# A change to a kernel

A Trainium2 kernel in raw Bass. Each change is traced through the code before it is run; then its result is given, and at the end why.

## The inputs

From the reference program:

~~~python
D_MODEL = 1024
BATCH = 1
SEQ = 256
DEPTH = 1
HG_HEADS = 8
HG_KEY_DIM = 128
HG_VAL_DIM = D_MODEL // HG_HEADS
HG_KEY = HG_HEADS * HG_KEY_DIM
HG_VAL = HG_HEADS * HG_VAL_DIM
HG_CHUNK = 64
SG_GROUPS = 8
SG_GROUP_DIM = 64
SG_WIDTH = SG_GROUPS * SG_GROUP_DIM
SG_CHUNK = 128
FFN_HIDDEN = ((8 * D_MODEL // 3 + 255) // 256) * 256
PLE_DIM = 256
EPS = 1e-6
IN_SPLITS = (HG_KEY, HG_KEY, HG_KEY, HG_VAL, HG_VAL, SG_WIDTH, SG_WIDTH, D_MODEL, D_MODEL)
N_IN = HG_KEY * 3 + HG_VAL * 2 + SG_WIDTH * 2 + D_MODEL * 2
DEPTH_2 = 2
N_MIXERS = 2
FOURIER_GROUPS = 4
FOURIER_GROUP_DIM = D_MODEL // FOURIER_GROUPS
RET_HEADS = 4
RET_QK_DIM = D_MODEL // RET_HEADS
RET_V_DIM = 2 * RET_QK_DIM
RET_CHUNK = 128
ROPE_BASE = 10000.0
D_FF = -(-8 * D_MODEL // (3 * 256)) * 256
_drawn_inputs = setup_inputs
def setup_inputs(seed=0):
    out = dict(first_inputs(seed))
    for name, value in second_inputs(seed + 1).items():
        if name != "x":
            out[name + "_2"] = value
    return out
def setup_inputs(seed=0):
    import zlib
    import numpy as np
    out = dict(_drawn_inputs(seed))
    spreads = {}
    factors = {'sg_b': 2.684,
     'sg_ln_b': 5.742,
     'b_ada_2': 6.359,
     'norm_mix_g_2': 8.0,
     'norm_ffn_g_2': 8.0,
     'final_norm_g_2': 2.824,
     'b_ada_final_2': 4.281}
    for name, (base, spread) in spreads.items():
        noise = np.random.default_rng([zlib.crc32(name.encode()), seed]).standard_normal(out[name].shape)
        drawn = base * np.exp(spread * noise) if base else spread * noise
        out[name] = __import__('jax').numpy.asarray(drawn.astype(out[name].dtype))
    for name, factor in factors.items():
        out[name] = (out[name] * factor).astype(out[name].dtype)
    return out
~~~

## The kernel

This version passes the check below. Parts that the changes do not touch are left out, as marked.

~~~python
from contextlib import ExitStack
import concourse.bass as bass
from concourse import mybir
F32 = mybir.dt.float32
F32R = mybir.dt.float32r
U8 = mybir.dt.uint8
ALU = mybir.AluOpType
ACT = mybir.ActivationFunctionType
AX = mybir.AxisListType
P = 128
S = 256
TT = S // P
D = 1024
KT = D // P
# ... lines 15 to 18 left out
RH = 4
RV = 512
# ... lines 21 to 25 left out
GROUPS = FT // 2
# ... lines 27 to 31 left out
W0 = {}
NW = 0
for _name, _n in STAGES:
    W0[_name] = NW
    NW += _n
FIRST = 2
NADA = 56
# ... lines 39 to 66 left out
def plan_psum():
# ... lines 68 to 75 left out
    jobs, release, split, counts, splits, k = {}, [], {}, {}, 0, 0
    table = [("norm0", 4, "norm"), ("sgu", 2, "sgu_read"), ("pa", 16, "p_copied"),
# ... lines 78 to 84 left out
             ("norm4", 4, "norm"), ("sc", 4, "sc_read"), ("rows2", 2, "row_copied"),
             ("av", 8, "av_read"), ("ty", 8, "split"), ("norm5", 4, "norm"),
             ("h2", GROUPS, "split"), ("rows3", 2, "row_copied"), ("norm6", 4, "fin_read")]
    for name, n, kind in table:
        jobs[name] = k
        for _ in range(n):
# ... lines 91 to 97 stand in the diff
                counts[sem] = counts.get(sem, 0) + 1
                release.append((sem, counts[sem]))
            k += 1
    return use, jobs, release, split
USE, JOB, RELEASE, SPLIT = plan_psum()
def tile_job(name, t):
    return JOB["norm2b"] if name == "norm2" and t else JOB[name] + 2 * t
RQ = {}
NRQ = 0
for _name, _n in [("norm0", 2), ("ln", 2), ("pva", 2), ("pvb", 2), ("mix", 4), ("ffn", 2),
                  ("norm2", 2), ("norm3", 2), ("norm4", 2), ("av", 8), ("norm5", 2), ("norm6", 2)]:
    RQ[_name] = NRQ
# ... lines 110 to 113 left out
def program(nc, stream, x, pT, cols, rows, sg_wT, masks, ident, dft, rot, decay, outT):
    with ExitStack() as ctx:
# ... lines 116 to 121 left out
        ht = [sb("ht_hi", 96, [P, KT, S], F32R), sb("ht_lo", 104, [P, KT, S], F32R)]
        gt = [sb("gt_hi", 112, [P, FT, S], F32R), sb("gt_lo", 134, [P, FT, S], F32R)]
        xres = sb("xres", 156, [P, TT, D])
        xn = sb("xn", 164, [P, TT, D])
        idn = sb("idn", 172, [P, P])
        ones = sb("ones", 172.5, [P, P])
        col = sb("col", 173, [P, NCOL])
        mod = sb("mod", 173.875, [P, 112])
        moda = sb("moda", 174.375, [P, 5, 8])
        lbt = sb("lbt", 174.75, [P, 5, 16])
        expo = sb("expo", 175.125, [P, 4])
        st = sb("st", 175.25, [P, NRQ, 3, 4])
# ... lines 134 to 136 left out
        hb = sb("hb", 181.25, [P, 2, 512])
# ... lines 138 to 159 left out
        on = sb("on", 92, [P, TT, 512])
# ... lines 161 to 180 left out
        outb = sb("outb", 185.25, [P, 4, 512])
        pair = [ctx.enter_context(nc.psum_tensor(f"pair{i}", [P, 2, 512], F32)) for i in range(2)]
        tp = [ctx.enter_context(nc.psum_tensor(f"tp{i}", [P, 512], F32)) for i in range(2)]
        warm = ctx.enter_context(nc.psum_tensor("warm", [P, 512], F32))
        sems = {}
        def sem(name):
            if name not in sems:
                sems[name] = ctx.enter_context(nc.semaphore(name))
            return sems[name]
# ... lines 190 to 194 left out
        evac = [sem("evac0"), sem("evac1")]
        tp_done = sem("tp_done")
# ... lines 197 to 202 stand in the diff
        rstd_done = sem("rstd_done")
        xn_done = sem("xn_done")
        x_ready = sem("x_ready")
        x_in = [sem("x_in0"), sem("x_in1")]
        small_in = sem("small_in")
# ... lines 208 to 241 left out
        def colv(name, i, n=1):
            return col[:, COLS[name] + i:COLS[name] + i + n]
        def at_least(eng, s, value):
            if value > 0:
                eng.wait_ge(s, value)
# ... lines 247 to 250 left out
        def _(sp):
            sp.dma_start(xres[:, 0, :], x[:, 0, :]).then_inc(x_in[0], 16)
            sp.dma_start(idn[:], ident).then_inc(small_in, 16)
            sp.dma_start(col[:], cols).then_inc(small_in, 16)
            sp.dma_start(raw[:, 0, :], stream[0]).then_inc(landed[0], 16)
            sp.dma_start(xres[:, 1, :], x[:, 1, :]).then_inc(x_in[1], 16)
            for n in range(1, RAW):
                sp.dma_start(raw[:, n, :], stream[n]).then_inc(landed[n], 16)
            for n in range(RAW, NRAW):
                sp.wait_ge(raw_done, n + 1 - RAW)
# ... lines 261 to 267 stand in the diff
        @block.gpsimd
        def _(pool):
# ... lines 270 to 273 left out
            def rsqrt(q, n=1, w=1):
                for r in range(q, q + n):
                    pool.wait_ge(ms_done, r + 1)
                    g.tensor_tensor(st[:, r, 2, 0:w], st[:, r, 1, 0:w], expo[:, 0:w], ALU.pow).then_inc(rstd_done, 1)
# ... lines 278 to 316 left out
        def _(pe):
# ... lines 318 to 325 left out
            def claim(k):
                if k >= 2:
                    name, value = RELEASE[k - 2]
                    pe.wait_ge(sem(name), value)
# ... lines 330 to 357 left out
            def turned_head(w, use, norm, split):
                wait_split(split, 2)
                for c in range(4):
                    wait_chunk(w + c)
                    if c % 2 == 0:
                        claim_pair(use + c // 2)
                    wide_part(w + c, use + c // 2, c % 2, 0)
                    if c == 2:
                        norm()
                wait_split(split, 4)
                for c in range(4):
                    wide_part(w + c, use + c // 2, c % 2, 1)
            def outer(w, n, use, src, k0=0, before={}, after={}):
                m = max(0, n - 4)
                order = [(c, t) for c in range(m) for t in range(TT)] + [(c, t) for t in range(TT) for c in range(m, n)]
                for c, t in order:
# ... lines 374 to 379 left out
                    for half in range(2):
                        for k in range(2):
                            for m, (a, b) in enumerate([(1, 0), (0, 0), (0, 1)]):
                                mm = pe.matmul(pair[(use + t) % 2][:, half, :], src(a, k0 + 2 * c + k, t),
# ... lines 384 to 386 left out
                    if t == TT - 1:
                        mm.then_inc(w_used, 1)
                    elif c == n - 1:
                        mm.then_inc(half_ready, 1)
# ... lines 391 to 394 left out
            def turn(k, srcs):
                claim(k)
                for n, a in enumerate(srcs):
                    mm = pe.transpose(tp[k % 2][:, n * P:(n + 1) * P], a, idn[:])
                mm.then_inc(tp_done, 1)
            def turn_tile(name, src, t, ready, n):
                def go():
                    pe.wait_ge(ready, n)
                    for half in range(2):
# ... lines 404 to 409 stand in the diff
                pe.wait_ge(dg_done, n_done)
                for half in range(2):
                    k = JOB[name] + half
                    claim(k)
                    pe.matmul(tp[k % 2][:], ones[:], dg[:, 4 * half:4 * half + 4, :].rearrange("p a b -> p (a b)"),
                              start=True, stop=True).then_inc(tp_done, 1)
# ... lines 416 to 418 left out
            def ffn(name, jobs, norm, split):
                turned_head(W0[name], USE[name], norm, split)
                hidden(name, jobs, 0)
                for j in range(FIRST, GROUPS):
                    wide(W0[name] + 2 * j, USE[name] + j)
                    hidden(name, jobs, j - 1)
            def down(name, jobs, after):
                outer(W0[name], GROUPS, USE[name], tiles(gt),
                      before={(0, 0): lambda: wait_split(jobs, GROUPS - 2),
                              (GROUPS - 2, 0): lambda: wait_split(jobs, GROUPS - 1),
                              (GROUPS - 1, 0): lambda: wait_split(jobs, GROUPS)},
                      after={(0, 1): lambda: hidden(name.replace("down", "ffn"), jobs, GROUPS - 1), **after})
            def levels(half, name):
                job = JOB["pa" if half == 0 else "pb"]
                for lv in range(8):
# ... lines 434 to 437 left out
                    for s in range(2):
                        k = job + 2 * lv + s
                        claim(k)
                        for hd in range(HH):
                            mm = pe.matmul(tp[k % 2][:, hd * P:(hd + 1) * P], sk[:, hd, s * P:(s + 1) * P],
                                           sq[:, hd, s * P:(s + 1) * P], start=True, stop=True)
                        mm.then_inc(tp_done, 1)
            def across(half):
# ... lines 446 to 448 left out
                for s in range(2):
# ... lines 450 to 452 left out
                    for hd in range(HH):
                        mm = pe.matmul(tp[k % 2][:, hd * P:(hd + 1) * P], ks[:, hd, s * P:(s + 1) * P],
                                       qs[:, hd, (1 - s) * P:(2 - s) * P], start=True, stop=True)
                    mm.then_inc(tp_done, 1)
            def values(half):
                pe.wait_ge(sem("p_copied"), 16 * half + 16)
                pe.wait_ge(sem("off_copied"), 2 * half + 2)
                for t in range(TT):
                    k = JOB["pva" if half == 0 else "pvb"] + t
                    claim(k)
                    for hd in range(HH):
                        for s in range(2):
                            mm = pe.matmul(tp[k % 2][:, hd * P:(hd + 1) * P], at[:, s, hd, t * P:(t + 1) * P],
                                           vv[:, s, (HH * half + hd) * P:(HH * half + hd + 1) * P],
                                           start=(s == 0), stop=(s == 1))
                    mm.then_inc(tp_done, 1)
            pe.wait_ge(consts, 1)
# ... lines 470 to 477 stand in the diff
                    if name == "ba" and c == 0:
                        pe.wait_ge(ln_done, 2)
                        pe.wait_ge(sgu_in, 48)
                        for t in range(TT):
                            k = JOB["sgu"] + t
                            claim(k)
                            for gr in range(8):
                                mm = pe.matmul(tp[k % 2][:, gr * 64:(gr + 1) * 64], sgw[:, gr, :],
                                               vg[:, t, gr * 64:(gr + 1) * 64], start=True, stop=True)
                            mm.then_inc(tp_done, 1)
# ... lines 488 to 502 left out
            outer(W0["wb"], 2, USE["wb"], lambda part, k, t: bt[part][:, t, k * P:(k + 1) * P],
                  after={(1, 0): lambda: across(1), (0, 1): lambda: values(1)})
            turn_tile("ta", zg, 0, a_out, 3)()
            outer(W0["wa"], 4, USE["wa"], tiles(gt),
                  before={(0, 0): lambda: wait_split("ta", 2), (0, 1): lambda: wait_split("ta", 4)},
                  after={(1, 0): turn_tile("ta", zg, 1, a_out, 4),
                         (0, 1): turn_tile("tm", ga, 0, merged, 1)})
# ... lines 510 to 517 stand in the diff
                  after={(0, 0): turn_tile("tx", xres, 0, x_ready, 3)})
# ... lines 519 to 525 stand in the diff
                for gr in range(4):
                    k = JOB["dft1b" if t else "dft1"] + gr
                    claim(k)
                    for d in range(2):
                        for n, (a, b) in enumerate(passes(ht, cs)):
                            mm = pe.matmul(tp[k % 2][:], a[:, 2 * gr + d, t * P:(t + 1) * P], b[:, d, 0:512],
                                           start=(d == 0 and n == 0), stop=(d == 1 and n == 2))
# ... lines 533 to 539 stand in the diff
                k = JOB["dft2"] + gr
                claim(k)
                for m in range(2):
                    for n, (t, part) in enumerate([(0, 0), (0, 1), (1, 0), (1, 1)]):
                        for o, (a, b) in enumerate(passes(tt, cs)):
                            mm = pe.matmul(tp[k % 2][:, m * S:(m + 1) * S],
                                           a[:, t, gr, part * S + m * P:part * S + (m + 1) * P],
                                           b[:, t, 2 * part * S:(2 * part + 1) * S],
                                           start=(n == 0 and o == 0), stop=(n == 3 and o == 2))
# ... lines 549 to 559 stand in the diff
            for c in range(4):
                wide_chunk(W0["rvb"] + c, USE["rvb"] + c // 2, c % 2)
                if c == 1:
                    pe.wait_ge(rot_done, 4)
                if c:
                    for hd in ((), (0,), (1, 2), (3,))[c]:
                        k = JOB["sc"] + hd
                        claim(k)
                        for s in range(2):
                            for d in range(2):
                                mm = pe.matmul(tp[k % 2][:, s * S:(s + 1) * S], kr[:, hd, d, s * P:(s + 1) * P],
                                               qr[:, hd, d, :], start=(d == 0), stop=(d == 1))
                        mm.then_inc(tp_done, 1)
            gate_rows("rows2", 3, dgb)
            def turn_head(hd):
                pe.wait_ge(y_done, hd + 1)
                for t in range(TT):
                    turn(JOB["ty"] + 2 * hd + t, [gg[:, t, (4 * hd + k) * P:(4 * hd + k + 1) * P] for k in range(4)])
            for c in range(8):
                wide_chunk(W0["rg"] + c, USE["rg"] + c // 2, c % 2)
                if c == 0:
                    wait_evac(pe, USE["rvb"])
                    wait_evac(pe, USE["rvb"] + 1)
                    pe.wait_ge(sem("sc_read"), RH)
                if c < RH:
                    for t in range(TT):
                        k = JOB["av"] + 2 * c + t
                        claim(k)
                        for s in range(2):
                            mm = pe.matmul(tp[k % 2][:], ar[:, c, s, t * P:(t + 1) * P], vr[:, s, c * RV:(c + 1) * RV],
                                           start=(s == 0), stop=(s == 1))
                        mm.then_inc(tp_done, 1)
                elif c > RH:
                    turn_head(c - RH - 1)
# ... lines 594 to 604 stand in the diff
            def split_hi(w):
                if w >= NW:
                    return
                n = AT_RAW["w", w]
                at_least(act, landed[n % RAW], 16 * (n // RAW + 1))
                if w >= WS:
                    at_least(act, w_used, w - WS + 1)
                sc.activation(w_hi[:, w % WS, :], raw[:, n % RAW, :], ACT.Copy).then_inc(hi_done, 1)
            def tick(w):
                split_hi(w + WS)
            def pair_ready(w):
                at_least(act, w_used, w + 1)
            def evacuate(dst, use, func, scale=1.0, last=True):
                ins = sc.activation(dst, pair[use % 2][:], func, scale=scale)
                if last:
                    ins.then_inc(evac[use % 2], 1)
            def hi(k, dst, src=None):
                if src is None:
                    at_least(act, tp_done, k + 1)
                    src = tp[k % 2][:]
                sc.activation(dst, src, ACT.Copy).then_inc(t_hi, 1)
# ... lines 626 to 638 stand in the diff
                else:
                    pair_ready(w)
                sc.activation(xn[:, t, :].rearrange("p (a b) -> p a b", a=2), pair[(use + t) % 2][:], ACT.Square,
                              accum_out=st[:, q, 0, 0:1]).then_inc(ss_done, 1)
            def turned(k, dst, q, t):
                hi(k, dst[0][:, 4 * q:4 * q + 4, t * P:(t + 1) * P], _four(tp[k % 2][:], k))
# ... lines 645 to 647 left out
            def _four(a, k):
                act.wait_ge(tp_done, k + 1)
                return a.rearrange("p (k s) -> p k s", k=4)
            def stage_level(half, lv):
                if lv == 0:
                    if half:
                        act.wait_ge(tp_done, JOB["pa"] + 16)
                    act.wait_ge(evac[USE["qa" if half == 0 else "qb"] % 2], USE["qa" if half == 0 else "qb"] // 2 + 1)
                    sc.activation(sq[:], qf[:], ACT.Copy).then_inc(hg_staged, 1)
# ... lines 657 to 674 left out
            def value_squares(half):
                for t in range(TT):
# ... lines 677 to 680 left out
                    sc.activation(osq[:, t, :], tp[k % 2][:], ACT.Square).then_inc(pv_sq, 1)
# ... lines 682 to 684 left out
            def ffn(name, jobs):
                w, use = W0[name], USE[name]
                for j in range(GROUPS):
                    pair_ready(w + 2 * j + 1)
                    if j >= 2:
                        act.wait_ge(tp_done, JOB[jobs] + j - 1)
                    sc.activation(prod[:, j % 2, :, :], pair[(use + j) % 2][:, :, 0:256], ACT.Silu).then_inc(silu_done, 1)
                    if j:
                        hidden_his(jobs, j - 1)
                    tick(w + 2 * j)
                    tick(w + 2 * j + 1)
            def _two(a, k):
                act.wait_ge(tp_done, k + 1)
                return a.rearrange("p (a b) -> p a b", a=2)
            def gate_rows(name, row):
                for half in range(2):
                    k = JOB[name] + half
                    act.wait_ge(tp_done, k + 1)
# ... lines 703 to 716 stand in the diff
            pair_ready(1)
            evacuate(u[:], USE["zu"], ACT.Gelu)
# ... lines 719 to 723 left out
            def head_gates(half):
                q, f, b = ("qa", "fa", "ba") if half == 0 else ("qb", "fb", "bb")
                tick(W0[q])
                if half:
                    act.wait_ge(tp_done, JOB["offa"] + 2)
# ... lines 729 to 731 left out
                sc.activation(qf[:], pair[USE[q] % 2][:].rearrange(as4, b=2), ACT.Silu).then_inc(evac[USE[q] % 2], 1)
# ... lines 733 to 739 left out
                sc.activation(kf[:], pair[USE[f] % 2][:].rearrange(as4, b=2), ACT.Sigmoid, scale=-1.0).then_inc(evac[USE[f] % 2], 1)
                tick(W0[f] + 1)
                tick(W0[b])
                if half:
                    for t in range(TT):
                        hi(JOB["tb"] + t, bt[0][:, t, :])
                pair_ready(W0[b] + 1)
# ... lines 747 to 761 stand in the diff
                    if lv % 2 == 1:
                        pair_ready(w)
                        dst, func = plan[lv // 2]
                        use = USE[name0] + lv // 2
                        evacuate(dst, use, func)
# ... lines 767 to 786 left out
            turned_tile("tm", ht, 1)
            w = W0["wout"]
            for t in range(TT):
                post_squares(RQ["mix"] + 2 * t, t, w + 3, USE["wout"], 3)
# ... lines 791 to 799 stand in the diff
            for c in range(GROUPS - 4):
                tick(w + c)
                if c == 0:
                    hidden_his("h0", GROUPS - 1)
                    act.wait_ge(p_in, 16)
                    sc.activation(pt[0][:], praw[:], ACT.Copy).then_inc(pt_hi, 1)
# ... lines 806 to 825 left out
            sc.activation(cs[0][:], csr[:], ACT.Copy).then_inc(cs_hi, 1)
# ... lines 827 to 830 left out
            for t in range(TT):
# ... lines 832 to 835 left out
                sc.activation(gsig[:, t, :].rearrange("p (a b) -> p a b", a=2), pair[(USE["pleg"] + t) % 2][:],
                              ACT.Sigmoid).then_inc(evac[(USE["pleg"] + t) % 2], 1)
                if t:
                    dft_his("dft1", 0, (0, 1))
                norm_squares(RQ["norm2"] + t, t, 5 + t)
# ... lines 841 to 847 stand in the diff
            for gr in range(4):
                k = JOB["dft2"] + gr
# ... lines 850 to 856 stand in the diff
                    gate_rows("rows1", grow[1])
# ... lines 858 to 864 stand in the diff
                pair_ready(W0[name] + 2 * c + 1)
                evacuate(vr[:, :, gr * RV:(gr + 1) * RV], USE[name] + c, ACT.Copy)
                tick(W0[name] + 2 * c + 1)
            values("rva", 0)
            values("rva", 1)
# ... lines 870 to 887 left out
                tick(W0["rg"] + 2 * gr + 1)
            tick(W0["ro"])
# ... lines 890 to 896 stand in the diff
                    gate_rows("rows3", grow[1])
                tick(w)
                if w == W0["down2"]:
# ... lines 900 to 905 stand in the diff
            steps = [0]
            def link(ins):
                steps[0] += 1
                ins.then_inc(step, 1)
# ... lines 910 to 921 left out
            def ada(a):
                n = AT_RAW["a", a]
                dve.wait_ge(landed[n % RAW], 16 * (n // RAW + 1))
                for half in range(2):
                    src = raw[:, n % RAW, half * D:(half + 1) * D]
                    ins = v.scalar_tensor_tensor(out=src, in0=src, scalar=1.0, in1=crow[:], op0=ALU.mult, op1=ALU.mult,
                                                 accum_out=mod[:, 2 * a + half:2 * a + half + 1])
                ins.then_inc(raw_done, 1)
            def tick(w):
                split_lo(w + WS)
                if w in ADA_STATIC:
                    ada(ADA_STATIC[w])
# ... lines 934 to 938 left out
            def mean_square(q):
                dve.wait_ge(ss_done, SS[q])
                v.tensor_scalar(st[:, q, 1, 0:1], st[:, q, 0, 0:1], 1.0 / D, EPS, ALU.mult, ALU.add).then_inc(ms_done, 1)
                dve.wait_ge(rstd_done, q + 1)
            def two(a):
                return a.rearrange("p (a b) -> p a b", a=2)
            def norm(q, t, before=None):
# ... lines 946 to 973 stand in the diff
            def turned(k, dst, hi32, q, t):
                where = (slice(None), slice(4 * q, 4 * q + 4), slice(t * P, (t + 1) * P))
                lo(k, dst[1][where], hi32[where], tp[k % 2][:].rearrange("p (k s) -> p k s", k=4))
            def turned_tile(name, dst, hi32, t):
                for q in range(2):
                    turned(JOB[name] + 2 * t + q, dst, hi32, q, t)
            def post(q, t, use, row):
                mean_square(q)
                p = (use + t) % 2
                v.scalar_tensor_tensor(out=two(xn[:, t, :]), in0=pair[p][:], scalar=st[:, q, 2, 0:1], in1=two(row),
                                       op0=ALU.mult, op1=ALU.mult).then_inc(evac[p], 1)
                wait_evac(dve, use + t)
                v.tensor_tensor(xres[:, t, :], xres[:, t, :], xn[:, t, :], ALU.add).then_inc(x_ready, 1)
            def gated_post(t, use, w, halves, row, rows):
# ... lines 988 to 990 left out
                v.tensor_tensor(two(xn[:, t, :]), pair[p][:], two(row), ALU.mult).then_inc(evac[p], 1)
                wait_evac(dve, use + t)
                v.tensor_tensor(xres[:, t, :], xres[:, t, :], xn[:, t, :], ALU.add).then_inc(x_ready, 1)
            def mod_columns(a, b, used):
                dve.wait_ge(raw_done, AT_RAW["a", used - 1] + 1)
                link(v.tensor_tensor(mod[:, a:b], mod[:, a:b], colv("b_ada", a, b - a), ALU.add))
            def mod_scale(n, at_col, gain):
                link(v.scalar_tensor_tensor(out=moda[:, n, :], in0=mod[:, at_col:at_col + 8], scalar=1.0, in1=gain,
                                            op0=ALU.add, op1=ALU.mult))
            def gate_diagonals(at_col, read=None, dg=dg):
                if read is not None:
                    dve.wait_ge(tp_done, read)
                for m in range(KT):
                    ins = v.tensor_scalar(dg[:, m, :], idn[:], mod[:, at_col + m:at_col + m + 1], None, ALU.mult)
# ... lines 1005 to 1008 left out
            def ffn(name, jobs):
                w, use = W0[name], USE[name]
                for j in range(GROUPS):
                    dve.wait_ge(silu_done, GROUPS * int(name[-1]) + j + 1)
                    v.tensor_tensor(prod[:, j % 2, :, :], prod[:, j % 2, :, :], pair[(use + j) % 2][:, :, 256:512],
                                    ALU.mult).then_inc(evac[(use + j) % 2], 1)
                    if j:
                        hidden_los(jobs, j - 1)
                    if j >= FIRST:
                        ada(ADA_AT[w + 2 * j - 1])
                    tick(w + 2 * j)
                    tick(w + 2 * j + 1)
# ... lines 1021 to 1076 left out
            def take_scores(half, lv):
                for s in range(2):
                    k = JOB["pa" if half == 0 else "pb"] + 2 * lv + s
                    dve.wait_ge(tp_done, k + 1)
# ... lines 1081 to 1083 left out
                    v.copy_predicated(at[:, s, :, s * P:(s + 1) * P], msk[:, lv:lv + 1, :].to_broadcast([P, HH, P]),
                                      tp[k % 2][:].rearrange("p (a b) -> p a b", a=HH)).then_inc(sem("p_copied"), 1)
            def head_outputs(half):
                q = RQ["pva" if half == 0 else "pvb"]
                for t in range(TT):
                    dve.wait_ge(pv_sq, 2 * half + t + 1)
                    link(v.tensor_reduce(st[:, q + t, 0, :], osq[:, t, :].rearrange("p (a b) -> p a b", a=HH), AX.X, ALU.add))
                    v.tensor_scalar(st[:, q + t, 1, :], st[:, q + t, 0, :], 1.0 / P, EPS, ALU.mult, ALU.add).then_inc(ms_done, 1)
                for t in range(TT):
# ... lines 1093 to 1095 left out
                    v.tensor_tensor(on[:, t, :].rearrange("p (a b) -> p a b", a=HH),
                                    tp[k % 2][:].rearrange("p (a b) -> p a b", a=HH),
                                    st[:, q + t, 2, :].unsqueeze(2).to_broadcast([P, HH, P]), ALU.mult).then_inc(sem("pv_read"), 1)
                dve.wait_ge(zg_done, half + 1)
                for t in range(TT):
# ... lines 1101 to 1108 stand in the diff
            norm(RQ["norm0"] + 1, 1)
            split_lo(2)
            split_lo(3)
            norm_jobs("norm0", 1, colv("mix_pre", 0, 8))
            gamma = colv("gamma", 0, 16)
# ... lines 1114 to 1174 left out
            def merge(t):
                ready(USE["wa"], t, W0["wa"] + 3, 2)
                p = (USE["wa"] + t) % 2
                v.tensor_tensor(two(ga[:, t, :]), two(ga[:, t, :]), pair[p][:], ALU.mult).then_inc(evac[p], 1)
                wait_evac(dve, USE["wa"] + t)
                v.tensor_tensor(ga[:, t, :], ga[:, t, :], gb[:, t, :], ALU.add).then_inc(merged, 1)
# ... lines 1181 to 1194 left out
            turned_tile("tm", ht, ht32, 1)
            dve.wait_ge(prow_in, 16)
            w = W0["wout"]
# ... lines 1198 to 1209 stand in the diff
            for c in range(GROUPS - 4):
                tick(w + c)
                if c == 0:
                    hidden_los("h0", GROUPS - 1)
                    mod_columns(0, 24, 18)
# ... lines 1215 to 1234 left out
            for t in range(TT):
# ... lines 1236 to 1239 left out
                v.tensor_tensor(xres[:, t, :], xres[:, t, :], xn[:, t, :], ALU.add).then_inc(x_ready, 1)
# ... lines 1241 to 1249 left out
            for gr in range(4):
                k = JOB["dft2"] + gr
                lo(k, ht[1][:, 2 * gr:2 * gr + 2, :], ht32[:, 2 * gr:2 * gr + 2, :], tp[k % 2][:].rearrange("p (a b) -> p a b", a=2))
                if gr != 2:
                    tick(w - 2 + (gr + 1) // 2)
# ... lines 1255 to 1266 stand in the diff
                tick(w)
                norm_jobs(name, 1, scale, shift)
            boundary(W0["fo"] + 3, USE["fo"], 7, grow[0][:], 2, RQ["norm3"], "norm3", moda[:, 1, :], mod[:, 24:32])
            ffn("ffn1", "h1")
            for w in range(W0["down1"], W0["down1"] + GROUPS - 4):
# ... lines 1272 to 1282 left out
            for n, name in enumerate(("rq", "rk")):
                dst = qr if n == 0 else kr
# ... lines 1285 to 1352 left out
            ffn("ffn2", "h2")
            tick(W0["down2"])
            hidden_los("h2", GROUPS - 1)
            mod_columns(88, 96, 53)
# ... lines 1357 to 1369 stand in the diff
    from concourse.bass_utils import run_bass_kernel_spmd
    def get(name):
        return np.ascontiguousarray(inputs[name])
# ... lines 1373 to 1390 left out
    ri, fi, fo = get("w_ret_in_2")[0], get("w_ffn_in_2"), get("w_ffn_out_2")
# ... lines 1392 to 1402 left out
    for half, h in enumerate("ab"):
# ... lines 1404 to 1409 left out
    def columns(a):
        return a.reshape(-1, P).T
# ... lines 1412 to 1447 left out
        args.append(nc.dram_tensor(name, a.shape, mybir.dt.from_np(a.dtype), kind="ExternalInput").ap())
# ... lines 1449 to 1452 left out
~~~

## The check

Each version is built for the chip and then run in the instruction-level simulator with its race detector on. The run must end, and the outputs must be finite and agree with the reference within bounds. A version can fail by a data race, a semaphore race, a deadlock, NaN or inf, wrong values, a read of memory that it has not written, or a refusal by the build. The simulator fills memory that was never written with NaN and refuses most reads of bytes that still belong to an earlier tile.

## Change 1, to the kernel above

~~~diff
--- before.py
+++ after.py
@@ -91,7 +91,9 @@
             if kind in ("norm", "split"):
                 split[k] = splits
                 splits += 1
-            sem = {"norm": "norm_read", "split": "lo_done"}.get(kind, kind)
+            half = (k - jobs[name]) % 2
+            sem = {"norm": ("norm_read", "norm_act")[half], "fin_read": ("fin_read", "fin_act")[half],
+                   "split": "lo_done"}.get(kind, kind)
             if kind == "split":
                 release.append((sem, splits))
             else:
@@ -197,6 +199,7 @@
         t_hi = sem("t_hi")
         lo_done = sem("lo_done")
         norm_read = sem("norm_read")
+        norm_act = sem("norm_act")
         crow_in = sem("crow_in")
         ss_done = sem("ss_done")
         ms_done = sem("ms_done")
@@ -261,7 +264,7 @@
                 sp.dma_start(raw[:, n % RAW, :], stream[n]).then_inc(landed[n % RAW], 16)
             for j in range(4):
                 t, half = j // 2, j % 2
-                sp.wait_ge(sem("fin_read"), j + 1)
+                sp.wait_ge(sem("fin_act" if half else "fin_read"), t + 1)
                 dst = outT[4 * half:4 * half + 4, :, t * P:(t + 1) * P].rearrange("k p s -> p k s")
                 sp.dma_start(dst, outb[:, j, :].rearrange("p (k s) -> p k s", k=4)).then_inc(out_done, 16)
             sp.wait_ge(out_done, 64)
@@ -404,6 +407,18 @@
                         turn(tile_job(name, t) + half,
                              [src[:, t, (4 * half + k) * P:(4 * half + k + 1) * P] for k in range(4)])
                 return go
+            def norm_tile(name, t, n):
+                def go():
+                    pe.wait_ge(xn_done, n)
+                    for half in range(2):
+                        k = tile_job(name, t) + half
+                        claim(k)
+                        for f in range(4):
+                            mm = pe.matmul(tp[k % 2][:, f * P:(f + 1) * P],
+                                           xres[:, t, (4 * half + f) * P:(4 * half + f + 1) * P], xn[:, t, 0:P],
+                                           start=True, stop=True)
+                        mm.then_inc(tp_done, 1)
+                return go
             def wait_split(name, n):
                 pe.wait_ge(lo_done, SPLIT[JOB[name]] + n)
             def gate_rows(name, n_done, dg=dg):
@@ -470,8 +485,8 @@
             for n in range(WARM):
                 pe.matmul(warm[:, 384:512], ones[:], ones[:], start=(n == 0), stop=(n == WARM - 1))
             pe.wait_ge(small_in, 32)
-            turn_tile("norm0", xn, 0, xn_done, 1)()
-            turned_head(W0["zu"], USE["zu"], turn_tile("norm0", xn, 1, xn_done, 2), "norm0")
+            norm_tile("norm0", 0, 1)()
+            turned_head(W0["zu"], USE["zu"], norm_tile("norm0", 1, 2), "norm0")
             for name in ("qa", "fa", "ba"):
                 for c in range(2):
                     feat(W0[name] + c, USE[name], c)
@@ -510,8 +525,8 @@
             outer(W0["wout"], 4, USE["wout"], tiles(ht),
                   before={(0, 0): lambda: wait_split("tm", 2), (0, 1): lambda: wait_split("tm", 4)},
                   after={(1, 0): turn_tile("tm", ga, 1, merged, 2),
-                         (2, 1): turn_tile("norm1", xn, 0, xn_done, 3)})
-            ffn("ffn0", "h0", turn_tile("norm1", xn, 1, xn_done, 4), "norm1")
+                         (2, 1): norm_tile("norm1", 0, 3)})
+            ffn("ffn0", "h0", norm_tile("norm1", 1, 4), "norm1")
             down("down0", "h0", after={})
             pe.wait_ge(pt_done, 1)
             outer(W0["ple"], 1, USE["ple"], tiles(pt),
@@ -519,7 +534,7 @@
             outer(W0["pleg"], 4, USE["pleg"], tiles(ht),
                   before={(0, 0): lambda: wait_split("tx", 2), (0, 1): lambda: wait_split("tx", 4)},
                   after={(1, 0): turn_tile("tx", xres, 1, x_ready, 4),
-                         (1, 1): turn_tile("norm2", xn, 0, xn_done, 5)})
+                         (1, 1): norm_tile("norm2", 0, 5)})
             wait_split("norm2", 2)
             pe.wait_ge(cs_done, 1)
             for t in range(TT):
@@ -533,7 +548,7 @@
                     mm.then_inc(tp_done, 1)
                 if t == 0:
                     gate_rows("rows0", 1)
-                    turn_tile("norm2", xn, 1, xn_done, 6)()
+                    norm_tile("norm2", 1, 6)()
                     wait_split("norm2b", 2)
             for gr in range(4):
                 wait_split("dft1b", gr + 1)
@@ -549,11 +564,11 @@
                 mm.then_inc(tp_done, 1)
             outer(W0["fo"], 4, USE["fo"], tiles(ht),
                   before={(c, 0): lambda c=c: wait_split("dft2", c + 1) for c in range(4)},
-                  after={(1, 1): turn_tile("norm3", xn, 0, xn_done, 7)})
-            ffn("ffn1", "h1", turn_tile("norm3", xn, 1, xn_done, 8), "norm3")
+                  after={(1, 1): norm_tile("norm3", 0, 7)})
+            ffn("ffn1", "h1", norm_tile("norm3", 1, 8), "norm3")
             down("down1", "h1", after={(4, 1): lambda: gate_rows("rows1", 2),
-                                       (GROUPS - 3, 1): turn_tile("norm4", xn, 0, xn_done, 9)})
-            turned_head(W0["rva"], USE["rva"], turn_tile("norm4", xn, 1, xn_done, 10), "norm4")
+                                       (GROUPS - 3, 1): norm_tile("norm4", 0, 9)})
+            turned_head(W0["rva"], USE["rva"], norm_tile("norm4", 1, 10), "norm4")
             for name in ("rq", "rk"):
                 for c in range(4):
                     feat(W0[name] + c, USE[name] + c // 2, c % 2)
@@ -594,11 +609,11 @@
             outer(W0["ro"], 8, USE["ro"], tiles(gt),
                   before={(0, 0): lambda: wait_split("ty", 2), (2, 0): lambda: wait_split("ty", 4),
                           (4, 0): lambda: wait_split("ty", 6), (6, 0): lambda: wait_split("ty", 8)},
-                  after={(0, 1): lambda: turn_head(RH - 1), (5, 1): turn_tile("norm5", xn, 0, xn_done, 11)})
-            ffn("ffn2", "h2", turn_tile("norm5", xn, 1, xn_done, 12), "norm5")
+                  after={(0, 1): lambda: turn_head(RH - 1), (5, 1): norm_tile("norm5", 0, 11)})
+            ffn("ffn2", "h2", norm_tile("norm5", 1, 12), "norm5")
             down("down2", "h2", after={(4, 1): lambda: gate_rows("rows3", 4),
-                                       (GROUPS - 2, 1): turn_tile("norm6", xn, 0, xn_done, 13)})
-            turn_tile("norm6", xn, 1, xn_done, 14)()
+                                       (GROUPS - 2, 1): norm_tile("norm6", 0, 13)})
+            norm_tile("norm6", 1, 14)()
         @block.scalar
         def _(act):
             sc = nc.scalar
@@ -626,13 +641,23 @@
             def norm_squares(q, t, n_x):
                 act.wait_ge(x_ready, n_x) if n_x else act.wait_ge(x_in[t], 16)
                 sc.activation(xn[:, t, :], xres[:, t, :], ACT.Square, accum_out=st[:, q, 0, 0:1]).then_inc(ss_done, 1)
-            def norm_his(name, t):
+            def norm_scaled(name, t, scale, shift, dst):
+                k = tile_job(name, t) + 1
+                act.wait_ge(tp_done, k + 1)
+                if k in SPLIT:
+                    at_least(act, lo_done, SPLIT[k] - 1)
+                for m in range(4):
+                    f = 4 + m
+                    ins = sc.activation(dst[:, m * P:(m + 1) * P], tp[k % 2][:, m * P:(m + 1) * P], ACT.Identity,
+                                        scale=scale[:, f:f + 1], bias=0.0 if shift is None else shift[:, f:f + 1])
+                ins.then_inc(sem(RELEASE[k][0]), 1)
+            def norm_his(name, t, scale, shift=None):
+                k = tile_job(name, t)
+                norm_scaled(name, t, scale, shift, hb[:, (k + 1) % 2, :])
                 for half in range(2):
-                    k = tile_job(name, t) + half
-                    n = RELEASE[k][1]
-                    act.wait_ge(norm_read, n)
-                    hi(k, ht[0][:, 4 * half:4 * half + 4, t * P:(t + 1) * P],
-                       hb[:, k % 2, :].rearrange("p (k s) -> p k s", k=4))
+                    act.wait_ge(sem(RELEASE[k + half][0]), RELEASE[k + half][1])
+                    hi(k + half, ht[0][:, 4 * half:4 * half + 4, t * P:(t + 1) * P],
+                       hb[:, (k + half) % 2, :].rearrange("p (k s) -> p k s", k=4))
             def post_squares(q, t, w, use, halves):
                 if t == 0:
                     act.wait_ge(half_ready, halves)
@@ -703,14 +728,14 @@
                     sc.activation(row[:, half * 512:(half + 1) * 512], tp[k % 2][:], ACT.Copy).then_inc(sem("row_copied"), 1)
             norm_squares(RQ["norm0"], 0, 0)
             split_hi(0)
-            norm_his("norm0", 0)
+            norm_his("norm0", 0, colv("mix_pre", 0, 8))
             split_hi(1)
             norm_squares(RQ["norm0"] + 1, 1, 0)
             for w in range(2, WS):
                 split_hi(w)
             act.wait_ge(crow_in, 16)
             sc.activation(crow[:], crow[:], ACT.Silu).then_inc(ca_done, 1)
-            norm_his("norm0", 1)
+            norm_his("norm0", 1, colv("mix_pre", 0, 8))
             act.wait_ge(lb_e, 1)
             sc.activation(lbt[:, 1, :], lbt[:, 0, :], ACT.Exp).then_inc(lb_e, 1)
             tick(0)
@@ -747,15 +772,15 @@
                 sc.activation(tb[:], pair[USE[b] % 2][:].rearrange(as4, b=2), ACT.Sigmoid)
                 sc.activation(kb[:], pair[USE[b] % 2][:].rearrange(as4, b=2), ACT.Sigmoid, scale=-1.0).then_inc(evac[USE[b] % 2], 1)
                 tick(W0[b] + 1)
-            def boundary(w, q, name, n_x):
+            def boundary(w, q, name, n_x, scale, shift):
                 norm_squares(q, 0, n_x)
                 tick(w - 3)
+                norm_his(name, 0, scale, shift)
                 tick(w - 2)
-                norm_his(name, 0)
                 tick(w - 1)
                 norm_squares(q + 1, 1, n_x + 1)
                 tick(w)
-                norm_his(name, 1)
+                norm_his(name, 1, scale, shift)
             def gated_chunks(half, name0, plan):
                 for lv in range(8):
                     w = W0[name0] + lv
@@ -791,9 +816,11 @@
                 if t == 0:
                     tick(w)
                 norm_squares(RQ["mix"] + 2 * t + 1, t, 1 + t)
-                tick(w + 3 if t else w + 1)
-                norm_his("norm1", t)
+                if t:
+                    tick(w + 3)
+                norm_his("norm1", t, colv("ffn_pre", 0, 8))
                 if t == 0:
+                    tick(w + 1)
                     tick(w + 2)
             ffn("ffn0", "h0")
             w = W0["down0"]
@@ -841,7 +868,7 @@
                 if t:
                     dft_his("dft1", 0, (2, 3))
                     gate_rows("rows0", grow[0])
-                norm_his("norm2", t)
+                norm_his("norm2", t, moda[:, 0, :], mod[:, 0:8])
                 if t == 0:
                     tick(w - 3)
             dft_his("dft1b", 1, range(4))
@@ -850,7 +877,7 @@
                 hi(k, ht[0][:, 2 * gr:2 * gr + 2, :], _two(tp[k % 2][:], k))
                 if gr != 2:
                     tick(w - 2 + (gr + 1) // 2)
-            boundary(W0["fo"] + 3, RQ["norm3"], "norm3", 7)
+            boundary(W0["fo"] + 3, RQ["norm3"], "norm3", 7, moda[:, 1, :], mod[:, 24:32])
             ffn("ffn1", "h1")
             for w in range(W0["down1"], W0["down1"] + GROUPS - 4):
                 if w == W0["down1"] + 4:
@@ -858,7 +885,7 @@
                 tick(w)
                 if w == W0["down1"]:
                     hidden_his("h1", GROUPS - 1)
-            boundary(W0["down1"] + GROUPS - 1, RQ["norm4"], "norm4", 9)
+            boundary(W0["down1"] + GROUPS - 1, RQ["norm4"], "norm4", 9, moda[:, 2, :], mod[:, 48:56])
             def values(name, gr):
                 c = gr % 2
                 tick(W0[name] + 2 * c)
@@ -890,7 +917,7 @@
             head_his(3)
             for w in range(W0["ro"] + 1, W0["ro"] + 4):
                 tick(w)
-            boundary(W0["ro"] + 7, RQ["norm5"], "norm5", 11)
+            boundary(W0["ro"] + 7, RQ["norm5"], "norm5", 11, moda[:, 3, :], mod[:, 72:80])
             ffn("ffn2", "h2")
             for w in range(W0["down2"], W0["down2"] + GROUPS - 1):
                 if w == W0["down2"] + 3:
@@ -900,6 +927,7 @@
                     hidden_his("h2", GROUPS - 1)
             for t in range(TT):
                 norm_squares(RQ["norm6"] + t, t, 13 + t)
+                norm_scaled("norm6", t, moda[:, 4, :], mod[:, 96:104], outb[:, 2 * t + 1, :])
         @block.vector
         def _(dve):
             v = nc.vector
@@ -946,28 +974,31 @@
                 if before is not None:
                     tick(before)
                 mean_square(q)
-                v.tensor_scalar(xn[:, t, :], xres[:, t, :], st[:, q, 2, 0:1], None, ALU.mult).then_inc(xn_done, 1)
+                v.tensor_scalar(xn[:, t, 0:P], idn[:], st[:, q, 2, 0:1], None, ALU.mult).then_inc(xn_done, 1)
             def scaled(name, t, scale, shift, dst):
+                k = tile_job(name, t)
+                dve.wait_ge(tp_done, k + 1)
+                if k in SPLIT:
+                    at_least(dve, lo_done, SPLIT[k] - 1)
+                for f in range(4):
+                    ins = v.tensor_scalar(dst[:, f * P:(f + 1) * P], tp[k % 2][:, f * P:(f + 1) * P],
+                                          scale[:, f:f + 1], None if shift is None else shift[:, f:f + 1],
+                                          ALU.mult, *(() if shift is None else (ALU.add,)))
+                ins.then_inc(sem(RELEASE[k][0]), 1)
+            def norm_scaled(name, t, scale, shift=None):
+                scaled(name, t, scale, shift, hb[:, tile_job(name, t) % 2, :])
+            def norm_los(name, t):
                 for half in range(2):
                     k = tile_job(name, t) + half
-                    dve.wait_ge(tp_done, k + 1)
-                    if k in SPLIT:
-                        at_least(dve, lo_done, SPLIT[k] - 1)
-                    for m in range(4):
-                        f = 4 * half + m
-                        ins = v.tensor_scalar(dst(k, half)[:, m * P:(m + 1) * P], tp[k % 2][:, m * P:(m + 1) * P],
-                                              scale[:, f:f + 1], None if shift is None else shift[:, f:f + 1],
-                                              ALU.mult, *(() if shift is None else (ALU.add,)))
-                    ins.then_inc(sem(RELEASE[k][0]), 1)
-            def norm_jobs(name, t, scale, shift=None):
-                scaled(name, t, scale, shift, lambda k, half: hb[:, k % 2, :])
-                for half in range(2):
-                    k = tile_job(name, t) + half
-                    dve.wait_ge(norm_read, RELEASE[k][1])
+                    if half == 0:
+                        dve.wait_ge(norm_read, RELEASE[k][1])
                     dve.wait_ge(t_hi, SPLIT[k] + 1)
                     where = (slice(None), slice(4 * half, 4 * half + 4), slice(t * P, (t + 1) * P))
                     v.tensor_tensor(ht[1][where], hb[:, k % 2, :].rearrange("p (k s) -> p k s", k=4), ht32[where],
                                     ALU.subtract).then_inc(lo_done, 1)
+            def norm_jobs(name, t, scale, shift=None):
+                norm_scaled(name, t, scale, shift)
+                norm_los(name, t)
             def lo(k, dst, hi32, src):
                 at_least(dve, t_hi, SPLIT[k] + 1)
                 v.tensor_tensor(dst, src, hi32, ALU.subtract).then_inc(lo_done, 1)
@@ -1101,8 +1132,8 @@
                     dve.wait_ge(sem("pv_read"), 2 * half + t + 1)
                     z = zg[:, t, half * 512:(half + 1) * 512]
                     v.tensor_tensor(z, z, on[:, t, :], ALU.mult).then_inc(a_out, 1)
+            dve.wait_ge(small_in, 32)
             norm(RQ["norm0"], 0)
-            dve.wait_ge(small_in, 32)
             norm_jobs("norm0", 0, colv("mix_pre", 0, 8))
             split_lo(0)
             split_lo(1)
@@ -1198,12 +1229,11 @@
             for t in range(TT):
                 dve.wait_ge(x_again[t], 16)
                 post(RQ["mix"] + 2 * t, t, USE["wout"], prow[:, 0, :])
-                norm(RQ["mix"] + 2 * t + 1, t, w + 2 if t else None)
+                norm(RQ["mix"] + 2 * t + 1, t, w + 2 if t else w)
                 if t:
                     tick(w + 3)
                 norm_jobs("norm1", t, colv("ffn_pre", 0, 8))
                 if t == 0:
-                    tick(w)
                     tick(w + 1)
             ffn("ffn0", "h0")
             w = W0["down0"]
@@ -1255,12 +1285,13 @@
             mod_columns(24, 40, 21)
             mod_scale(1, 32, colv("ffn_g", 0, 8))
             def boundary(w, use, halves, row, rows, q, name, scale, shift, columns=None):
+                if columns is not None:
+                    columns()
                 gated_post(0, use, w, halves, row, rows)
                 norm(q, 0)
-                if columns is not None:
-                    columns()
-                norm_jobs(name, 0, scale, shift)
+                norm_scaled(name, 0, scale, shift)
                 tick(w - 3)
+                norm_los(name, 0)
                 tick(w - 2)
                 gated_post(1, use, w, halves, row, rows)
                 norm(q + 1, 1, w - 1)
@@ -1357,13 +1388,12 @@
             gate_diagonals(88)
             for w in range(W0["down2"] + 1, W0["down2"] + GROUPS - 1):
                 tick(w)
+            mod_columns(96, 112, NADA)
+            mod_scale(4, 104, colv("fin_g", 0, 8))
             for t in range(TT):
                 gated_post(t, USE["down2"], W0["down2"] + GROUPS - 1, 10, grow[1][:], 8)
                 norm(RQ["norm6"] + t, t)
-                if t == 0:
-                    mod_columns(96, 112, NADA)
-                    mod_scale(4, 104, colv("fin_g", 0, 8))
-                scaled("norm6", t, moda[:, 4, :], mod[:, 96:104], lambda k, half: outb[:, k - JOB["norm6"], :])
+                scaled("norm6", t, moda[:, 4, :], mod[:, 96:104], outb[:, 2 * t, :])
 def kernel(**inputs):
     import numpy as np
     import concourse.bacc as bacc
~~~

### Trace

1. The hunks, in order.
- plan_psum: kinds "norm" and "fin_read" alternate by `half = (k - jobs[name]) % 2` between norm_read/norm_act and fin_read/fin_act.
- New semaphore norm_act.
- SP output loop waits `fin_act` or `fin_read` at `t + 1`.
- PE: new `norm_tile`, four matmuls `xres` block × `xn[:, t, 0:P]` into `tp[k % 2]`; it replaces `turn_tile` for norm0 to norm6.
- ACT: new `norm_scaled` reads `tp` of the odd job, with pointer `scale`/`bias`, and writes `hb` or `outb`; `norm_his` and `boundary` take scale and shift; some ticks move.
- DVE: `norm` writes `idn * rstd` into `xn[:, t, 0:P]`; `scaled` does the even job only; `norm_los` split off; `small_in` wait moved up; ticks move; `columns()` and the final `mod_columns`/`mod_scale` move earlier.

2. Arithmetic. `out[m, n] = sum_p xres[p, m] * xn[p, n]`, with xn = diag(rstd), gives `xres[n, m] * rstd[n]`, the normalised transpose. Both operands are F32 in SBUF, [128,128]; the output is 128 columns of one PSUM bank. Each matmul has start and stop set, which clears bits and not data, and nothing accumulates, so four outputs share the bank safely. DVE reads `idn` after `dve.wait_ge(small_in, 32)`.

3. Release counts. norm0 has jobs 0 to 3: RELEASE = (norm_read,1), (norm_act,1), (norm_read,2), (norm_act,2). DVE increments `RELEASE[k][0]` for k = tile_job, ACT for k + 1; each semaphore has one writer. Is `tile_job("norm2", 1)` = JOB["norm2b"] half 0? `k - jobs[name]` = 0 there, so yes. norm6: j = 0..3 waits fin_read≥1, fin_act≥1, fin_read≥2, fin_act≥2, against `outb[:, 0]` (DVE), 1 (ACT), 2, 3. These match. Banks: DVE reads `tp[k % 2]` and ACT `tp[(k+1) % 2]`, two separate PSUM tensors.

4. New PE read of `xres[:, t]`. Written before: ACT `norm_squares` waits `x_ready` or `x_in[t]`, then ss_done, DVE `mean_square`, `xn_done`, `pe.wait_ge(xn_done, n)`. Overwritten after: the next DVE add to `xres[:, t]` comes after `norm_los`, which waits `t_hi` at `SPLIT[k] + 1`; for half 1 ACT raised that after `act.wait_ge(tp_done, k + 1)` on the odd job. The same chain covers later writes to `xn[:, t]`. The `x_again` DMA and its wait are left out, so a reload into xres after norm0 cannot be traced.

5. `hb` reuse by ACT. The odd job k waits `lo_done ≥ SPLIT[k] - 1`. For norm0 job 3, SPLIT = 3 and the wait is 2: the lo of job 1, last reader of `hb[:, 1]`, is done. DVE's `norm_los` drops the norm wait for half 1, but `t_hi` follows `act.wait_ge(sem(RELEASE[k + half][0]), ...)` on norm_act, so the write of hb is ordered.

6. Tick moves, deadlock. ACT `boundary` now does `tick(w-3)`, `norm_his(0)`, `tick(w-2)`. For norm3, w = fo+3. In `outer` with n = 4, m = 0 and the order is (0,0)..(3,0),(0,1)..(3,1). `tick(fo)` waits `w_used ≥ fo+1`, given at (0,1); `norm_tile` runs after (1,1) and needs `xn_done` 7, which DVE gives after `gated_post(0)` and `norm(q, 0)`; ACT's `norm_squares` precedes the tick. DVE `norm_scaled`, `tick(w-3)`, `norm_los` needs ACT's split and `t_hi`, both ahead of ACT's `tick(w-2)`. The printed lines show no cycle. `split_lo` and the ADA_STATIC table are left out.

7. New ACT reads of `moda` and `mod`, written by DVE in `mod_columns` and `mod_scale`. Both writes go through `link`, which increments `step`; its last lines are left out, and its use in `head_outputs` for a reduce read by the next DVE op is that of a completion wait on DVE. ACT never waits on `step`, so each read needs a chain through `xn_done` or another semaphore raised after the write.
- norm0, norm1: `colv(...)`, from `small_in`. DVE waits it before `norm`, and PE waits `small_in, 32` before `tp_done`. Ordered.
- norm2: `mod_columns(0, 24, 18)` runs in the down0 loop, long before `norm` for norm2. The `mod_scale(0, ...)` line is left out.
- norm3: `mod_columns(24, 40, 21)` and `mod_scale(1, 32, ...)` stand before `boundary`, thus before `xn_done` 7, PE's wait, `tp_done`, ACT's wait. Closed.
- norm5: `columns()` is now first in `boundary`, ahead of `norm(q, 0)`; the same chain holds.
- norm6: `mod_columns(96, 112, NADA)` and `mod_scale(4, ...)` now precede the t loop, hence `xn_done` 13.

8. Can the moved column work deadlock? `mod_columns` waits `raw_done ≥ AT_RAW["a", used-1] + 1`. `ada` on DVE increments `raw_done`, so the last needed `ada` must be earlier in DVE's stream. Final case: between the old place and the new one stand only `gated_post(0)` and `norm(q, t)` with `before=None`; neither calls `tick` or `ada`. In `boundary` the move crosses `gated_post(0)` and `norm(q, 0)`, again without a tick. `raw_done` may also count `split_lo` increments from DVE, which the move does not cross. Lines 988 to 990 of `gated_post` are left out. Does an early write to `mod` hit a reader? The columns written are new ranges; earlier ACT reads use other columns.

9. norm1 ticks. DVE at t = 0: `post`, `norm(q, 0, w)` ticks w before `mean_square`. ACT at t = 0: `post_squares`, `tick(w)`, `norm_squares` waiting `x_ready` 1. ACT's `tick(w)` needs `w_used ≥ w+1` at (0,1) and does not depend on `xn_done`; DVE's `split_lo(w+WS)` can follow it. PE passes (1,1), (2,1), then waits `xn_done` 3. ACT `norm_his` follows, then `tick(w+1)`, `tick(w+2)`; DVE `norm_jobs`, then `tick(w+1)`. PE's (3,1) uses chunk w+3, split earlier. At t = 1, DVE ticks w+2, then w+3 before `norm_jobs`; ACT ticks w+3 before `norm_his`. All four ticks remain on both engines, in order.

10. norm6 on ACT. The loop is `norm_squares(t)`, `norm_scaled(t)`. At t = 0 ACT waits `tp_done` of job 1. PE's `claim` for it concerns rows3, released by ACT's `gate_rows("rows3")` earlier. At t = 1 ACT waits `x_ready` 14, which DVE gives after `scaled(0)` and `gated_post(1)`. PE's jobs 2 and 3 claim fin_read≥1 and fin_act≥1, both raised by then. `outb` sits at 185.25 beside `hb` at 181.25 (4 KiB), no overlap; whatever else aliases `outb` is left out, but ACT writes it only after `xn_done` 13, the point at which DVE wrote it before.

11. Operand legality. ACT Identity reads F32 PSUM, takes [128,1] F32 pointer scale and bias or `0.0`, and writes F32 SBUF. The Trainium skill's page on ScalarE activation tables states that scale and bias may be immediates or per-partition pointers, and its ScalarE page lists identity in every table set.

12. Weighing. No printed line yields a race, a count mismatch or a cycle. The riskiest new access is ACT reading `moda`/`mod` written by DVE; it is closed by moving the writes ahead of `.then_inc(xn_done, 1)`, followed by `pe.wait_ge(xn_done, n)` and `act.wait_ge(tp_done, k + 1)`. Residual risk lies in left-out lines (the norm2 scale, aliases of `xres` and `hb`). The forecast is a pass.

Verdict before the run: it passes the check (chance of passing: 71 in 100).

### Result

The version passed the check. It also gave the right result on a Trainium2 chip.

## Why change 1 passed

A near version failed with a data race:

~~~text
RaceCondition: Single-core race (core 0)
READ(idn_58) without proper synchronization with prior op WRITE(idn_58) that updates small_in to 16, but this READ only waited on small_in >= 0. The prior op is SDMA packets on HWDGE queue of SP (qSPDynamicHW) engines 0,1,2,3,4,5,6,7,8,9,10,11,12,13,14,15 (#1 on engine 0).
Prior Instruction I-124 :  SP DMACopy out=[dt.float32@idn_58_set:[[128, 128], [1, 128]]] in=[dt.float32@ident_set:[[128, 128], [1, 128]]] queue=qSPDynamicHW mode=Copy oob_is_err=True cce_op=AluOpType.bypass single_packet=False ant_dge_precooked=True  update:S[small_in]+=16
[cut]
~~~

From that version to this one:

~~~diff
--- before.py
+++ after.py
@@ -1133,6 +1133,6 @@
                     z = zg[:, t, half * 512:(half + 1) * 512]
                     v.tensor_tensor(z, z, on[:, t, :], ALU.mult).then_inc(a_out, 1)
+            dve.wait_ge(small_in, 32)
             norm(RQ["norm0"], 0)
-            dve.wait_ge(small_in, 32)
             norm_jobs("norm0", 0, colv("mix_pre", 0, 8))
             split_lo(0)
~~~

The place most open to a break is the first `norm` on DVE. Before the change it read `xres`; now it builds the diagonal from `idn[:]`, which SP loads with `sp.dma_start(idn[:], ident).then_inc(small_in, 16)`. The printed waits inside `norm` are `ss_done` and `rstd_done`, which lead back to `x_in[0]`, the semaphore of a different DMA. The Trainium skill's page "DMA: Bandwidth & Descriptors" states that only a DMA's full completion count shows its data has landed, and that a semaphore shared by two transfers in flight can be filled by either. `idn` and `col` each add 16 to `small_in`, so 32 covers both.

The change moves `dve.wait_ge(small_in, 32)` above `norm(RQ["norm0"], 0)`. The near version left it below. Its message reports a read of `idn_58` that "only waited on small_in >= 0" against I-124, the SP copy from `ident`. The reader is cut from the message; the two versions differ only in whether the wait stands before or after this `norm`, and the one read of `idn` in it is the `tensor_scalar` that builds the diagonal. In the original kernel the late wait was enough, since `norm` did not touch `idn` and `norm_jobs` read `col` after it.

ACT's new reads of `moda` and `mod` are ordered, where the lines are printed, by writes placed ahead of `xn_done`, then `pe.wait_ge(xn_done, n)` and `tp_done`. A version without those moves: not run.

The trace in hindsight. Step 2 held the deciding line, "DVE reads `idn` after `dve.wait_ge(small_in, 32)`", but gave it one sentence without showing that no other printed wait covers the load. Step 12 ranked ACT's reads of `moda`/`mod` as the riskiest access; the only failure on record is the `idn` read.

Steps 4 (`x_again` reload), 6 (`split_lo`), 8 (`gated_post`) and 10 (aliases of `outb`) rested on left-out lines. So did step 7, for `link`, the norm2 scale, "ACT never waits on `step`" and the `columns` argument of norm5. The simulator pass settles those doubts for the check, and the chip run gave the right result.

To carry over. When a change gives an instruction a new operand that a DMA loads, check that a wait for that DMA's full semaphore count stands ahead of the first such read on that engine or in its chain of waits. An existing wait may sit just after it.
